# Layer mixing a gated recurrence with three-branch attention, then layer norm

A Trainium2 kernel in Tile, and a series of changes to it. Each change is traced through the code, then its result is given.

The kernel runs one layer over 512 tokens of width 1024: input projections, a gated recurrence per head (hgrn), attention with compressed, selected and window keys, two gated branch projections, and an output projection with layer norm. The wf and wbr weight tiles stream through the three-slot strm tags and split2 turns each into a high and a low float32r part, so a projected product is three matmuls accumulated in PSUM. Working tiles share the 67 slots of t2, small ones the 8 slots of sm, and PA, PS, PT and PO hand out two PSUM slots each. _Weave holds generator chains, and the projections from qb0 to the branches call weave.tick() between their matmuls, so steps of hgrn, keys, queries and attention are emitted among the projections. keep_in_program_order fixes the order of the matmuls, transposes, DMAs, table-set preloads and a few vector instructions; everything else is ordered by the tracked reads and writes of tiles, by slot releases, by the order in which the code first writes the tiles of one tag and by the issue_after edges.

## The inputs

The reference program's inputs, by name, type and shape:

~~~text
x: float32 [1, 512, 1024]
w_in: float32 [1, 1024, 5912]
b_in: float32 [1, 5912]
pe_cmp_k: float32 [1, 32, 64]
w_cmp_k1: float32 [1, 2048, 128]
w_cmp_k2: float32 [1, 128, 64]
pe_cmp_v: float32 [1, 32, 64]
w_cmp_v1: float32 [1, 2048, 128]
w_cmp_v2: float32 [1, 128, 64]
hgrn_lb_logits: float32 [2, 512]
hgrn_norm_g: float32 [1, 512]
w_branch_a: float32 [1, 512, 1024]
w_branch_b: float32 [1, 512, 1024]
w_out: float32 [1, 1024, 1024]
ln_g: float32 [1, 1024]
ln_b: float32 [1, 1024]
~~~

## The kernel

This version passes the check below.

~~~python
from contextlib import ExitStack
import numpy as np
import concourse.bass as bass
import concourse.tile as tile
from concourse import mybir
from concourse._compat import with_exitstack
F32 = mybir.dt.float32
F32R = mybir.dt.float32r
I32 = mybir.dt.int32
AF = mybir.ActivationFunctionType
ALU = mybir.AluOpType
AX = mybir.AxisListType
S = 512
DM = 1024
P = 128
KT = DM // P
NEG = -1.0e30
ALPHA = 2.0 ** 0.25
EPS = 1e-5
C_Q, C_KV, C_G, C_ZA, C_QB, C_F, C_I, C_ZB, C_GA, C_GB = (
    0, 512, 1280, 1304, 1816, 2328, 2840, 3352, 3864, 4888)
C_END = 5912
_COLS = {"kcmp": C_KV, "vcmp": C_KV + 128, "kslc": C_KV + 256, "v0": C_KV + 384,
         "kwin": C_KV + 512, "v1": C_KV + 640}
for _n, _c, _k in (("qb", C_QB, 4), ("q", C_Q, 4), ("zb", C_ZB, 4), ("za", C_ZA, 4),
                   ("ga", C_GA, 8), ("gb", C_GB, 8)):
    _COLS.update({"%s%d" % (_n, _i): _c + 128 * _i for _i in range(_k)})
SEQ = "kcmp vcmp kslc kwin q0 q1 v zb0 q2 zb1 q3 zb2 zb3 za0 za1 za2 za3".split()
M_TILES = ("qb0 qb1 qb2 qb3 " + " ".join(SEQ).replace(" v ", " v0 v1 ") + " "
           "ga0 gb0 ga1 gb1 ga2 gb2 ga3 gb3 ga4 gb4 ga5 gb5 ga6 gb6 ga7 gb7").split()
M_INDEX = {n: i for i, n in enumerate(M_TILES)}
NB = 4 + len(M_TILES)
NV, PV = 256 + 24, 320
BRANCH = [("b", 0), ("b", 2), ("b", 4), ("a", 0), ("a", 2), ("b", 6), ("a", 4), ("a", 6)]
def _columns(name):
    c = np.arange(_COLS[name], _COLS[name] + 128)
    if name[0] == "q" and name[1] != "b" or name[:2] == "za":
        c = _COLS[name[:-1] + "0"] + 64 * int(name[-1]) + np.r_[0:64, 256:320]
    return c
O_LB = NB
O_NG = O_LB + 8
O_PEK = O_NG + 4
O_PEV = O_PEK + 16
O_END = O_PEV + 16
K_ID, K_TRI, K_CM, K_RV, K_SM, K_COS, K_SIN, K_MASK, K_END = (
    0, 128, 256, 384, 388, 900, 1412, 1924, 2436)
D = dict(h0=8, h2=4, h3=6, h4=2, h5=8, h6=5, n0=3, n1=2, n2=10, c0=1, c1=6, c2=7, c3=7,
         r0=5, p0=5, p1=13, a0=1, a1=3, a2=1, a3=1, a4=1, a5=1, s0=14, s1=21, s2=0, s3=3)
class _Weave:
    def __init__(self):
        self.now, self.runs = 0, []
    def start(self, chain, delay=0):
        self.runs.append([chain, self.now + delay])
    def tick(self):
        for run in list(self.runs):
            if run[1] <= self.now:
                wait = next(run[0], None)
                if wait is None:
                    self.runs.remove(run)
                else:
                    run[1] = self.now + wait
        self.now += 1
    def drain(self):
        while self.runs:
            self.tick()
@with_exitstack
def layer_kernel(ctx: ExitStack, tc: tile.TileContext, xT, xn, w0, wi, wf, wv, small, brow, consts,
                 w1, w2, wbr, wout, lng, lnb, out):
    nc = tc.nc
    V, A, G = nc.vector, nc.scalar, nc.gpsimd
    class T:
        @staticmethod
        def matmul(*a, **k):
            return tc.keep_in_program_order(nc.tensor.matmul(*a, **k))
        @staticmethod
        def transpose(*a, **k):
            return tc.keep_in_program_order(nc.tensor.transpose(*a, **k))
    def dma(o, i):
        tc.keep_in_program_order(nc.sync.dma_start(o, i))
    cst = ctx.enter_context(tc.tile_pool(name="cst", bufs=1))
    strm = ctx.enter_context(tc.tile_pool(name="strm", bufs=3))
    t2 = ctx.enter_context(tc.tile_pool(name="t2", bufs=67))
    sm = ctx.enter_context(tc.tile_pool(name="sm", bufs=8))
    pa = ctx.enter_context(tc.tile_pool(name="pa", bufs=2, space=bass.MemoryType.PSUM))
    pss = ctx.enter_context(tc.tile_pool(name="pss", bufs=2, space=bass.MemoryType.PSUM))
    pst = ctx.enter_context(tc.tile_pool(name="pst", bufs=2, space=bass.MemoryType.PSUM))
    pso = ctx.enter_context(tc.tile_pool(name="pso", bufs=2, space=bass.MemoryType.PSUM))
    def T2(n=512, dt=F32):
        return t2.tile([P, n], dt, name="t2", tag="t2")
    def SM(n, name):
        return sm.tile([P, n], F32, name="sm_" + name, tag="sm")
    def PA():
        return pa.tile([P, 512], F32, name="pa", tag="pa")
    def PS():
        return pss.tile([P, 512], F32, name="pss", tag="pss")
    def PT():
        return pst.tile([P, 512], F32, name="pst", tag="pst")
    def PO():
        return pso.tile([P, 512], F32, name="pso", tag="pso")
    def dma_act(o, i):
        tc.keep_in_program_order(A.dma_start(o, i))
    def act_set(name):
        return tc.keep_in_program_order(A.preload_act_table_set(name)).ins
    def split2(src, dst_hi, dst_lo):
        A.copy(dst_hi, src)
        V.tensor_tensor(dst_lo, src, dst_hi.bitcast(F32), ALU.subtract)
    first = T2(), T2()
    halves = slice(0, 256), slice(256, 512)
    for n in halves:
        dma(first[0][:, n], xT[:, 0, n])
        dma_act(first[1][:, n], w0[0][:, n])
    act_set("sigmoid_and_others")
    zero = T2(128)
    V.memset(zero, 0.0)
    warm = PO()
    for _ in range(7):
        T.matmul(warm[:, 0:128], zero, zero, start=True, stop=True)
    sml = cst.tile([P, O_END], F32, name="sml")
    con = cst.tile([P, K_SM], F32, name="con")
    xh, xl = [], []
    fps = [PO(), PO(), PS(), PS()]
    for kt in range(KT):
        xr, wr = first if kt == 0 else (T2(), T2())
        if kt:
            dma(xr, xT[:, kt])
            dma(wr, w0[kt])
        if kt == 4:
            dma(sml, small)
        h, l, wh, wl = T2(dt=F32R), T2(dt=F32R), T2(dt=F32R), T2(dt=F32R)
        xh.append(h)
        xl.append(l)
        if kt == 0:
            for n in halves:
                A.copy(h[:, n], xr[:, n])
                tc.keep_in_program_order(V.tensor_copy(wh[:, n], wr[:, n]))
                tc.keep_in_program_order(V.tensor_tensor(l[:, n], xr[:, n], h[:, n].bitcast(F32), ALU.subtract))
                tc.keep_in_program_order(V.tensor_tensor(wl[:, n], wr[:, n], wh[:, n].bitcast(F32), ALU.subtract))
            for i, j in ((0, 0), (1, 0), (0, 1), (1, 1)):
                for a, b in ((wh, h), (wh, l), (wl, h)):
                    for m in (2 * j, 2 * j + 1):
                        T.matmul(fps[m][:, halves[i]], a[:, 128 * m:128 * m + 128], b[:, halves[i]],
                                 start=i == 0 and a is wh and b is h, stop=False)
            continue
        A.copy(h, xr)
        V.tensor_copy(wh, wr)
        V.tensor_tensor(l, xr, h.bitcast(F32), ALU.subtract)
        V.tensor_tensor(wl, wr, wh.bitcast(F32), ALU.subtract)
        for a, b in ((wh, h), (wh, l), (wl, h)):
            for m in range(4):
                T.matmul(fps[m], a[:, 128 * m:128 * m + 128], b, start=False,
                         stop=kt == KT - 1 and a is wl)
    order = M_TILES + ["br%s%d" % b for b in BRANCH]
    raws, parts = {}, {}
    def load(i):
        if i < len(order) and i not in raws:
            raws[i] = strm.tile([P, 1024], F32, name="wraw", tag="wraw")
            dma(raws[i], wf[i] if i < len(M_TILES) else wbr[i - len(M_TILES)])
    def split(i):
        if i < len(order) and i not in parts:
            hi = strm.tile([P, 1024], F32R, name="whi", tag="whi")
            lo = strm.tile([P, 1024], F32R, name="wlo", tag="wlo")
            split2(raws[i], hi, lo)
            parts[i] = hi, lo
    for i in range(3):
        load(i)
    smask, cosT, sinT, amask = [T2() for _ in range(4)]
    dma(con, consts[:, 0:K_SM])
    for i, t in enumerate((smask, cosT, sinT, amask)):
        dma(t, consts[:, K_SM + 512 * i:K_SM + 512 * i + 512])
    ident = con[:, K_ID:K_ID + 128]
    tri = con[:, K_TRI:K_TRI + 128].bitcast(I32)
    cmask = con[:, K_CM:K_CM + 128].rearrange("p (i n) -> p i n", n=32)
    rvalid = con[:, K_RV:K_RV + 4]
    def bias(m):
        return sml[:, m:m + 1]
    ones = cst.tile([P, 32], F32, name="ones")
    G.memset(ones, 1.0 / 128.0)
    hbias = cst.tile([P, NB], F32, name="hbias")
    epst = cst.tile([P, 1], F32, name="epst")
    G.memset(epst, EPS)
    V.tensor_scalar(hbias, sml[:, 0:NB], 0.5, None, ALU.mult)
    attn_sb = [T2() for _ in range(4)]
    for t in attn_sb:
        G.memset(t, 0.0)
    kcB = cst.tile([P, 64], F32, name="kcB")
    vv = cst.tile([P, 4, 2, 256], F32R, name="vv")
    asum = cst.tile([P, 4, 512], F32, name="asum")
    vcB = cst.tile([P, 4, 128], F32, name="vcB")
    G.memset(kcB, 0.0)
    G.memset(vcB, 0.0)
    split(0)
    sig_f = []
    for m in range(4):
        s = T2()
        A.activation(s, fps[m], AF.Sigmoid, bias=bias(m))
        sig_f.append(s)
    split(1)
    weave = _Weave()
    def proj(name):
        i = M_INDEX[name]
        load(i + 3)
        split(i + 2)
        hi, lo = parts[i]
        ps = PA()
        for kt in range(KT):
            if kt % 2 == 0:
                weave.tick()
            c = slice(128 * kt, 128 * kt + 128)
            T.matmul(ps, hi[:, c], xh[kt], start=kt == 0, stop=False)
            T.matmul(ps, hi[:, c], xl[kt], start=False, stop=False)
            T.matmul(ps, lo[:, c], xh[kt], start=False, stop=kt == KT - 1)
        return ps, 4 + i
    def proj_i(tt):
        c = slice(128 * tt, 128 * tt + 128)
        ps = PA()
        for kt in range(KT):
            if kt % 2 == 0:
                weave.tick()
            T.matmul(ps, xh[kt][:, c], wis[kt][0], start=kt == 0, stop=False)
            T.matmul(ps, xh[kt][:, c], wis[kt][1], start=False, stop=False)
            T.matmul(ps, xl[kt][:, c], wis[kt][0], start=False, stop=kt == KT - 1)
        v = T2()
        tc.keep_in_program_order(V.tensor_tensor(v, ps, bri, ALU.add))
        vi.append(v)
    vtail = []
    def split_vtail():
        for k in range(2):
            raw, hi, lo = T2(NV), T2(NV, F32R), T2(NV, F32R)
            dma(raw, wv[k])
            split2(raw, hi, lo)
            vtail.append((hi, lo))
    def proj_v():
        i = M_INDEX["v0"]
        load(i + 3)
        split(i + 2)
        load(i + 4)
        for tt in range(4):
            c = slice(128 * tt, 128 * tt + 128)
            ps = PA()
            for kt in range(KT):
                if kt % 4 == 0:
                    weave.tick()
                if kt < 6:
                    n = slice(PV * (kt % 3), PV * (kt % 3) + NV)
                    hi, lo = (t[:, n] for t in parts[i + kt // 3])
                else:
                    hi, lo = vtail[kt - 6]
                T.matmul(ps[:, 0:NV], xh[kt][:, c], hi, start=kt == 0, stop=False)
                T.matmul(ps[:, 0:NV], xh[kt][:, c], lo, start=False, stop=False)
                T.matmul(ps[:, 0:NV], xl[kt][:, c], hi, start=False, stop=kt == KT - 1)
            v = T2(NV)
            tc.keep_in_program_order(V.tensor_tensor(v, ps[:, 0:NV], brv, ALU.add))
            vd = vv[:, tt].rearrange("p b (g c) -> p b g c", c=64)
            v4 = v[:, 0:256].rearrange("p (b g c) -> p b g c", b=2, c=64)
            split2(v4, vd[:, :, 0:4:3], vd[:, :, 1:3])
            G.tensor_copy(gat[:, tt], v[:, 256:NV])
            vts.append(vv[:, tt])
        gates()
        split(i + 3)
    def silu_tile(name):
        ps, m = proj(name)
        s, dst = T2(), T2()
        A.activation(s, ps, AF.Sigmoid, bias=bias(m))
        V.scalar_tensor_tensor(dst, ps, bias(m), s, ALU.add, ALU.mult)
        return dst
    def evac(name):
        ps, m = proj(name)
        r = T2()
        A.activation(r, ps, AF.Identity, bias=bias(m))
        return r
    def chunks(ap):
        return ap.rearrange("p (t c s) -> p t c s", c=2, s=64)
    def transpose4(src, n=4):
        ps = PT()
        for j in range(n):
            T.transpose(ps[:, 128 * j:128 * j + 128], src[:, 128 * j:128 * j + 128], ident)
        return ps
    lbt = cst.tile([P, 8], F32, name="lbt")
    lb, oml = lbt[:, 0:4], lbt[:, 4:8]
    def lower_bounds():
        l0, l1 = sml[:, O_LB:O_LB + 4], sml[:, O_LB + 4:O_LB + 8]
        lmx, lex = SM(4, "lmx"), SM(8, "lex")
        V.tensor_tensor(lmx, l0, l1, ALU.max)
        V.tensor_tensor(lex[:, 0:4], l0, lmx, ALU.subtract)
        V.tensor_tensor(lex[:, 4:8], l1, lmx, ALU.subtract)
        A.activation(lex, lex, AF.Exp)
        V.tensor_tensor(lmx, lex[:, 0:4], lex[:, 4:8], ALU.add)
        V.reciprocal(lmx, lmx)
        V.tensor_tensor(lb, lex[:, 0:4], lmx, ALU.mult)
        V.tensor_scalar(oml, lb, -1.0, 1.0, ALU.mult, ALU.add)
    ob = [None] * 4
    klf, osq, exps, zs = {}, {}, [], {}
    ngh = cst.tile([P, 4], F32, name="ngh")
    V.tensor_scalar(ngh, sml[:, O_NG:O_NG + 4], 0.5, None, ALU.mult)
    def hgrn(h):
        k, lf = klf[h]
        b = T2()
        V.tensor_tensor_scan(b, smask, lf, 0.0, ALU.mult, ALU.add)
        bc, kc, qc = chunks(b), chunks(k), chunks(qs[h])
        bl = bc[:, :, :, 63]
        cm = SM(16, "cm").rearrange("p (w t c) -> p w t c", w=2, c=2)
        V.memset(cm[:, 0, :, 1], 0.0)
        V.tensor_copy(cm[:, 0, :, 0], bl[:, :, 0])
        V.tensor_tensor(cm[:, 1, :, 0], bl[:, :, 0], bl[:, :, 1], ALU.add)
        V.tensor_copy(cm[:, 1, :, 1], bl[:, :, 1])
        eb, e1, e2 = T2(), T2(), T2()
        for w, e in ((1, e2), (0, e1)):
            V.tensor_tensor(chunks(e), cm[:, w].unsqueeze(3).to_broadcast([P, 4, 2, 64]), bc, ALU.subtract)
        yield D["h2"]
        A.activation(e2, e2, AF.Exp)
        A.activation(e1, e1, AF.Exp)
        A.activation(eb, b, AF.Exp)
        ke = T2(256)
        kev = ke.rearrange("p (t s) -> p t s", s=64)
        A.activation(kev, bc[:, :, 0], AF.Exp, scale=-1.0)
        dlab = SM(4, "dlab")
        A.activation(dlab, cm[:, 1, :, 0], AF.Exp)
        V.tensor_tensor(e2, e2, k, ALU.mult)
        yield D["h3"]
        V.tensor_tensor(e1, e1, k, ALU.mult)
        qeM, qeo = T2(), T2(256)
        ebc, qmc = chunks(eb), chunks(qeM)
        qov = qeo.rearrange("p (t s) -> p t s", s=64)
        V.tensor_tensor(qov, qc[:, :, 1], ebc[:, :, 1], ALU.mult)
        V.tensor_tensor(kev, kev, kc[:, :, 0], ALU.mult)
        V.tensor_tensor(qmc[:, :, 0], qc[:, :, 0], ebc[:, :, 0], ALU.mult)
        V.tensor_tensor(qmc[:, :, 1], qov, ebc[:, :, 0, 63:64].to_broadcast([P, 4, 64]), ALU.mult)
        yield D["h4"]
        kMT = T2()
        ps = transpose4(e2, 3)
        A.copy(kMT[:, 0:384], ps[:, 0:384])
        pst_ = PS()
        for u in range(2):
            T.matmul(chunks(pst_)[:, 2 * u:2 * u + 2, 0], ke[:, 128 * u:128 * u + 128],
                     qmc[:, 2 * u:2 * u + 2, 0], start=True, stop=True)
        for t in range(4):
            T.matmul(pst_[:, 128 * t + 64:128 * t + 128], e1[:, 128 * t:128 * t + 128],
                     qeo[:, 64 * t:64 * t + 64], start=True, stop=True)
        at = attn_sb[h]
        for v in range(2):
            V.copy_predicated(chunks(at[0:64])[:, v:4:2, 0],
                              tri[0:64, 0:64].unsqueeze(1).to_broadcast([64, 2, 64]),
                              chunks(pst_[64 * v:64 * v + 64])[:, v:4:2, 0])
        V.copy_predicated(chunks(at)[:, :, 1], tri[:, 64:128].unsqueeze(1).to_broadcast([P, 4, 64]),
                          chunks(pst_)[:, :, 1])
        yield D["h5"]
        while len(vi) < 4:
            yield 1
        vt = [vi[t][:, 128 * h:128 * h + 128] for t in range(4)]
        pu = PS()
        for t in range(3):
            c = slice(128 * t, 128 * t + 128)
            T.matmul(pu[:, c], kMT[:, c], vt[t], start=True, stop=True)
        st = T2()
        V.tensor_copy(st[:, 0:128], pu[:, 0:128])
        for t in (1, 2):
            c = slice(128 * t, 128 * t + 128)
            V.scalar_tensor_tensor(st[:, c], st[:, 128 * t - 128:128 * t], dlab[:, t:t + 1], pu[:, c],
                                   ALU.mult, ALU.add)
        yield D["h6"]
        po = PO()
        for t in range(4):
            c = slice(128 * t, 128 * t + 128)
            T.matmul(po[:, c], vt[t], at[:, c], start=t == 0, stop=False)
        for t in range(1, 4):
            c = slice(128 * t, 128 * t + 128)
            T.matmul(po[:, c], st[:, 128 * t - 128:128 * t], qeM[:, c], start=False, stop=t == 3)
        o, sq = T2(), T2()
        A.activation(sq, po, AF.Square)
        A.copy(o, po)
        osq[h] = o, sq
    def hgrn_norm():
        while len(osq) < 4:
            yield 1
        yield D["n0"]
        pm = PS()
        for h in range(4):
            T.matmul(pm[32 * h:32 * h + 32], ones, osq[h][1], start=True, stop=True)
        rs = T2()
        V.tensor_scalar(rs, pm, EPS, None, ALU.add)
        yield D["n1"]
        nat = act_set("natural_log_exp_and_others")
        with tc.issue_after(nat):
            A.activation(rs, rs, AF.Ln)
            A.activation(rs, rs, AF.Exp, scale=-0.5)
        exps.append(act_set("exp_and_others"))
        rms = []
        for h in range(4):
            rms.append(T2())
            for b in range(4):
                dma(rms[h][32 * b:32 * b + 32], rs[32 * h:32 * h + 32])
            yield 3
        yield D["n2"] - 9
        for h in range(4):
            while "zb%d" % h not in zs:
                yield 1
            o = osq[h][0]
            G.tensor_tensor(o, o, rms[h], ALU.mult)
            yield 2
            V.scalar_tensor_tensor(o, o, ngh[:, h:h + 1], zs["zb%d" % h], ALU.mult, ALU.mult)
            ob[h] = T2(dt=F32R), T2(dt=F32R)
            split2(o, *ob[h])
            yield 1
    def cmp_hidden(a, de):
        tt = T2()
        for g in range(2):
            for r in range(2):
                dma(tt[64 * r:64 * r + 64, 256 * g:256 * g + 256],
                            de[64 * g:64 * g + 64, 256 * r:256 * r + 256])
        mv = [T2(), T2()]
        mvv = [t.rearrange("p (j g n) -> p j g n", j=8, g=2) for t in mv]
        for t in mvv:
            G.memset(t[:, :, :, 31], 0.0)
        yield D["c0"]
        pe = sml[:, (O_PEK, O_PEV)[a]:(O_PEK, O_PEV)[a] + 16]
        ttv = tt.rearrange("p (g n e) -> p g n e", g=2, e=8)
        for jh in range(2):
            V.tensor_tensor(mvv[jh][:, :, :, 0:31], ttv[:, :, jh:jh + 31].rearrange("p g n e -> p e g n"),
                            pe[:, 8 * jh:8 * jh + 8].unsqueeze(2).unsqueeze(3).to_broadcast([P, 8, 2, 31]),
                            ALU.add)
        mvs[a] = mv
    mvs, ready = [None, None], set()
    def cmp_kv():
        yield D["c1"]
        while None in mvs:
            yield 1
        hp = PS()
        for j in range(16):
            for a in range(2):
                T.matmul(hp[64 * a:64 * a + 64, 0:128], mvs[a][j // 8][:, 64 * (j % 8):64 * (j % 8) + 64],
                         w1s[a][j // 4][:, 128 * (j % 4):128 * (j % 4) + 128], start=j == 0, stop=j == 15)
            if j == 7:
                yield 1
        he, hs = T2(128), T2(128)
        A.activation(he, hp[:, 0:128], AF.Exp, scale=-1.0)
        V.tensor_scalar(he, he, 1.0, None, ALU.add)
        V.reciprocal(he, he)
        V.tensor_tensor(hs, hp[:, 0:128], he, ALU.mult)
        yield D["c2"]
        ps = PT()
        T.transpose(ps[:, 0:128], hs, ident)
        hT = T2()
        V.tensor_copy(hT[:, 0:64], ps[:, 0:64])
        V.tensor_copy(hT[:, 64:320].rearrange("p (g r n) -> p g r n", g=2, r=4),
                      ps[:, 64:128].rearrange("p (g n) -> p g n", g=2).unsqueeze(2).to_broadcast([P, 2, 4, 32]))
        yield D["c3"]
        ps = PT()
        T.matmul(ps[:, 0:64], w2s[:, 0:128], hT[:, 0:64], start=True, stop=False)
        for g in range(2):
            T.matmul(ps[:, 64 + 64 * g:128 + 64 * g], hT[:, 64 + 128 * g:192 + 128 * g], w2s[:, 128:192],
                     start=False, stop=g == 1)
        for g in range(2):
            V.tensor_copy(kcB[64 * g:64 * g + 64, 32 * g:32 * g + 32], ps[64 * g:64 * g + 64, 32 * g:32 * g + 32])
        for g in range(2):
            for m in range(4):
                r = 32 * (2 * (m % 2) + g)
                dst, src = vcB[r:r + 32, m, 64 * g:64 * g + 64], ps[r:r + 32, 64 + 64 * g:128 + 64 * g]
                if m % 2:
                    V.tensor_copy(dst, src)
                else:
                    A.copy(dst, src)
        ready.add("cmp")
    gat = cst.tile([P, 4, 24], F32, name="gat")
    gv = gat.rearrange("p i (h b) -> p i h b", b=3)
    def gates():
        gflat = gat.rearrange("p i c -> p (i c)")
        A.activation(gflat, gflat, AF.Exp, scale=-1.0)
        V.tensor_scalar(gflat, gflat, 1.0, 2.0, ALU.add, ALU.mult)
        V.reciprocal(gflat, gflat)
        V.tensor_tensor(gv[:, :, :, 0], gv[:, :, :, 0], rvalid.unsqueeze(2).to_broadcast([P, 4, 8]), ALU.mult)
        ready.add("gates")
    def rope(raw):
        rot, r = T2(), T2()
        for b in range(4):
            dma(rot[32 * b:32 * b + 32], raw[32 * (b ^ 1):32 * (b ^ 1) + 32])
        V.tensor_tensor(r, raw, cosT, ALU.mult)
        return r, rot
    KH = [cst.tile([P, 2, 512], F32R, name="kh%d" % g) for g in range(2)]
    KL = [cst.tile([P, 2, 512], F32R, name="kl%d" % g) for g in range(2)]
    def keys(br, raw):
        r, rot = rope(raw)
        yield D["r0"]
        V.tensor_tensor(rot, rot, sinT, ALU.mult)
        for g in range(2):
            kd = T2()
            gs = slice(64 * g, 64 * g + 64)
            for b in range(2):
                V.tensor_tensor(kd[64 * b:64 * b + 64], r[gs], rot[gs], ALU.add)
            split2(kd, KH[g][:, br], KL[g][:, br])
            yield 1
        ready.add("keys%d" % br)
    QAB = {}
    def queries(m, q):
        r, rot = rope(q)
        yield D["r0"]
        V.tensor_tensor(rot, rot, sinT, ALU.mult)
        V.tensor_tensor(r, r, rot, ALU.add)
        ta, tb = T2(dt=F32R), T2(dt=F32R)
        for t, a, b in ((ta, 0, 64), (tb, 64, 0)):
            A.copy(t[a:a + 64], r[a:a + 64])
            V.tensor_tensor(t[b:b + 64], r[a:a + 64], t[a:a + 64].bitcast(F32), ALU.subtract)
        QAB[m] = ta, tb
    PTc = {}
    def cmp_probs(c):
        while "cmp" not in ready:
            yield 1
        ps = PS()
        for m in range(2):
            for i in range(4):
                T.matmul(ps[:, 128 * i + 64 * m:128 * i + 64 * m + 64],
                         qraw[2 * c + m][:, 128 * i:128 * i + 128], kcB, start=True, stop=True)
            if m == 0:
                yield 1
        s = T2()
        s4 = s.rearrange("p (i h n) -> p i h n", i=4, n=32)
        s3 = s.rearrange("p (x n) -> p x n", n=32)
        mx = SM(16, "mx")
        V.tensor_tensor(s4, ps.rearrange("p (i h n) -> p i h n", i=4, n=32),
                        cmask.unsqueeze(2).to_broadcast([P, 4, 4, 32]), ALU.add)
        V.tensor_reduce(mx, s3, AX.X, ALU.max)
        V.tensor_tensor(s3, s3, mx.unsqueeze(2).to_broadcast([P, 16, 32]), ALU.subtract)
        A.activation(s, s, AF.Exp, scale=0.125)
        yield D["p0"]
        while "gates" not in ready:
            yield 1
        V.tensor_reduce(mx, s3, AX.X, ALU.add)
        V.reciprocal(mx, mx)
        for m in range(2):
            mxm = mx.rearrange("p (i m g) -> p i m g", i=4, m=2)[:, :, m]
            V.tensor_tensor(mxm, mxm, gv.rearrange("p i (g m) b -> p i g m b", g=2)[:, :, :, 2 * c + m, 0], ALU.mult)
        V.tensor_tensor(s3, s3, mx.unsqueeze(2).to_broadcast([P, 16, 32]), ALU.mult)
        yield D["p1"]
        ps = transpose4(s)
        PTc[c] = T2()
        A.copy(PTc[c], ps)
    units = [(i, brs) for i in range(3, -1, -1) for brs in (((0,), (1,)) if i >= 2 else ((0, 1),))]
    probs, pv_at = {}, [0]
    def attn_scores():
        while not {"keys0", "keys1", "gates"} <= ready or len(QAB) < 4:
            yield 1
        for u, (i, brs) in enumerate(units):
            while u - pv_at[0] > 1:
                yield 1
            n, nb = 128 * (i + 1), len(brs)
            for ab in range(2):
                mn, den = SM(4 * nb, "mn"), SM(4 * nb, "dn")
                ts = []
                for m in range(4):
                    qst = QAB[m][ab][:, 128 * i:128 * i + 128]
                    ps = PS()
                    if nb == 1:
                        dst, kk = ps[:, 0:n], (KH[ab][:, brs[0], 0:n], KL[ab][:, brs[0], 0:n])
                    else:
                        dst = ps[:, 0:2 * n].rearrange("p (b k) -> p b k", b=2)
                        kk = (KH[ab][:, :, 0:n], KL[ab][:, :, 0:n])
                    T.matmul(dst, qst, kk[0], start=True, stop=False)
                    T.matmul(dst, qst, kk[1], start=False, stop=True)
                    p = T2()
                    for x in range(nb):
                        c, k = slice(n * x, n * x + n), slice(nb * m + x, nb * m + x + 1)
                        V.tensor_tensor_reduce(out=p[:, c], in0=ps[:, c], in1=amask[:, 512 - n:512],
                                               op0=ALU.add, op1=ALU.min, scale=-0.125, scalar=3.0e38,
                                               accum_out=mn[:, k])
                        A.activation(p[:, c], p[:, c], AF.Exp, bias=mn[:, k], scale=-1.0, accum_out=den[:, k])
                    ts.append(p)
                    yield 1
                yield D["a0"]
                V.reciprocal(den, den)
                den3 = den.rearrange("p (m b) -> p m b", b=nb)
                V.tensor_tensor(den3, den3, gv[:, i, 4 * ab:4 * ab + 4, 1 + brs[0]:1 + brs[0] + nb], ALU.mult)
                for m in range(4):
                    for x in range(nb):
                        c, k = slice(n * x, n * x + n), slice(nb * m + x, nb * m + x + 1)
                        if m % 2:
                            A.mul(ts[m][:, c], ts[m][:, c], den[:, k])
                        else:
                            V.tensor_scalar(ts[m][:, c], ts[m][:, c], den[:, k], None, ALU.mult)
                probs[u, ab] = ts
    def attn_values():
        while len(PTc) < 2:
            yield 1
        for m in range(4):
            po = PO()
            T.matmul(po, vcB[:, m], PTc[m // 2], start=True, stop=True)
            A.copy(asum[:, m], po)
            yield 1
        acc = None
        for u, (i, brs) in enumerate(units):
            n, last = 128 * (i + 1), None
            while (u, 1) not in probs or len(vts) < 4:
                yield 1
            if brs[0] == 0:
                acc = PO(), PO()
                yield D["a1"]
            def products():
                x, j, pts = last
                for ab in range(2):
                    v = vts[j][:, brs[x], 128 * ab:128 * ab + 128]
                    for k in range(2):
                        T.matmul(acc[ab], v, pts[ab][k], start=brs[x] == 0 and j == 0 and k == 0,
                                 stop=brs[x] == 1 and j == i and k == 1)
            for x in range(len(brs)):
                for j in range(i + 1):
                    pts = []
                    for ab in range(2):
                        ps = PT()
                        for m in range(4):
                            T.transpose(ps[:, 128 * m:128 * m + 128],
                                        probs[u, ab][m][:, n * x + 128 * j:n * x + 128 * j + 128], ident)
                        t = T2(dt=F32R), T2(dt=F32R)
                        split2(ps, *t)
                        pts.append(t)
                        if ab == 0:
                            yield D["a2"]
                    if last:
                        products()
                    last = x, j, pts
                    yield D["a3"]
            pv_at[0] = u + 1
            yield D["a4"]
            products()
            if brs[-1] == 1:
                o = T2()
                for ab in range(2):
                    own, other = slice(64 * ab, 64 * ab + 64), slice(64 - 64 * ab, 128 - 64 * ab)
                    A.copy(o[own], acc[ab][other])
                    V.tensor_tensor(o[own], o[own], acc[ab][own], ALU.add)
                dst = asum[:, :, 128 * i:128 * i + 128]
                G.tensor_tensor(dst, dst, o.rearrange("p (m q) -> p m q", m=4), ALU.add)
        yield D["a5"]
        for m in range(4):
            while "za%d" % m not in zs:
                yield 1
            r = asum[:, m]
            V.tensor_tensor(r, r, zs["za%d" % m], ALU.mult)
            oa[m] = T2(dt=F32R), T2(dt=F32R)
            split2(r, *oa[m])
            yield 1
    oa = [None] * 4
    vi, vts, wis = [], [], []
    bri, brv = T2(), T2(NV)
    dma(bri, brow[:, 0:512].to_broadcast([P, 512]))
    dma(brv, brow[:, 512:512 + NV].to_broadcast([P, NV]))
    qs = []
    for m in range(4):
        for kt in (2 * m, 2 * m + 1):
            raw, hi, lo = T2(), T2(dt=F32R), T2(dt=F32R)
            dma(raw, wi[kt])
            split2(raw, hi, lo)
            wis.append((hi, lo))
        qs.append(silu_tile("qb%d" % m))
    w2s = T2(192)
    w1s = [[T2() for _ in range(4)] for _ in range(2)]
    dma(w2s, w2)
    for a in range(2):
        for j in range(4):
            dma(w1s[a][j], w1[a, :, 512 * j:512 * j + 512])
    nat = act_set("natural_log_exp_and_others")
    with tc.issue_after(nat):
        lower_bounds()
        for h in range(4):
            k, lf = T2(), T2()
            fg = sig_f[h]
            V.tensor_scalar(fg, fg, oml[:, h:h + 1], lb[:, h:h + 1], ALU.mult, ALU.add)
            V.tensor_scalar(k, fg, -1.0, 1.0, ALU.mult, ALU.add)
            A.activation(lf, fg, AF.Ln)
            klf[h] = k, lf
    exps.append(act_set("exp_and_others"))
    def cmp_tile(a, name):
        ps, m = proj(name)
        de = T2()
        A.activation(de.rearrange("p (r u) -> p r u", r=2), ps.rearrange("p (u r) -> p r u", r=2),
                     AF.Identity, bias=bias(m))
        weave.start(cmp_hidden(a, de))
    qraw = []
    def q_tile(m):
        qraw.append(evac("q%d" % m))
        weave.start(queries(m, qraw[m]))
    for t in range(4):
        weave.start(hgrn(t), D["h0"])
        proj_i(t)
    for name in SEQ:
        if name[1:] == "cmp":
            cmp_tile("kv".index(name[0]), name)
            if name[0] == "v":
                weave.start(cmp_kv())
            continue
        if name[0] == "k":
            weave.start(keys(int(name == "kwin"), evac(name)))
            continue
        if name[0] == "q":
            m = int(name[1])
            if m == 0:
                split_vtail()
            q_tile(m)
            if m == 1:
                weave.start(cmp_probs(0), D["s1"])
                weave.start(hgrn_norm(), D["s2"])
            if m == 3:
                weave.start(cmp_probs(1), D["s3"])
                weave.start(attn_scores(), D["s0"])
                weave.start(attn_values())
            continue
        if name == "v":
            proj_v()
            continue
        ps, m = proj(name)
        z, t = T2(), T2()
        A.activation(z, ps, AF.Identity, bias=bias(m))
        with tc.issue_after(exps[-1]):
            A.activation(t, ps, AF.Tanh, bias=hbias[:, m:m + 1], scale=0.5)
        V.scalar_tensor_tensor(z, t, 1.0, z, ALU.add, ALU.mult)
        zs[name] = z
    gm = {}
    for i in range(8):
        for c in "ab":
            name = "g%s%d" % (c, i)
            ps, m = proj(name)
            gm[name] = T2()
            with tc.issue_after(exps[-1]):
                A.activation(gm[name], ps, AF.Tanh, bias=hbias[:, m:m + 1], scale=0.5)
    wo, woraw = [], {}
    lg, lbn = [T2(), T2()], [T2(), T2()]
    def load_out(kt):
        if kt < 8:
            woraw[kt] = [T2(), T2()]
            for hf in range(2):
                dma(woraw[kt][hf], wout[kt, :, 512 * hf:512 * hf + 512])
    def minus_mean(src, scale=1.0):
        s = SM(2, "rsum")
        for hf in range(2):
            A.activation(src[hf], src[hf], AF.Identity, scale=scale, accum_out=s[:, hf:hf + 1])
        nm = SM(1, "nm")
        V.tensor_scalar(nm, s[:, 0:1], s[:, 1:2], -1.0 / DM, ALU.add, ALU.mult)
        return nm
    def split_out(kt):
        hl = [(T2(dt=F32R), T2(dt=F32R)) for _ in range(2)]
        nm = minus_mean(woraw[kt])
        for raw, (hi, lo) in zip(woraw[kt], hl):
            A.activation(hi, raw, AF.Identity, bias=nm)
            V.scalar_tensor_tensor(lo, raw, nm, hi.bitcast(F32), ALU.add, ALU.subtract)
        wo.append(hl)
    y, rb = [], {}
    for n, (mix, m0) in enumerate(BRANCH):
        i = len(M_TILES) + n
        load(i + 3)
        split(i + 2)
        load_out(n)
        hi, lo = parts[i]
        if mix == "a" and m0 == 0:
            weave.drain()
        for m in (m0, m0 + 1):
            ps = (PA, PS)[m % 2]()
            for kt in range(4):
                if kt % 2 == 0:
                    weave.tick()
                o4 = (oa if mix == "a" else ob)[kt]
                c = slice(512 * (m - m0) + 128 * kt, 512 * (m - m0) + 128 * kt + 128)
                T.matmul(ps, hi[:, c], o4[0], start=kt == 0, stop=False)
                T.matmul(ps, hi[:, c], o4[1], start=False, stop=False)
                T.matmul(ps, lo[:, c], o4[0], start=False, stop=kt == 3)
            r = T2()
            V.scalar_tensor_tensor(r, gm["g%s%d" % (mix, m)], 1.0, ps, ALU.add, ALU.mult)
            if mix == "b":
                rb[m] = r
            else:
                V.tensor_tensor(r, r, rb[m], ALU.add)
                hl = T2(dt=F32R), T2(dt=F32R)
                split2(r, *hl)
                y.append(hl)
        if n >= 2:
            split_out(n - 2)
    split_out(6)
    split_out(7)
    for hf in range(2):
        n = slice(512 * hf, 512 * hf + 512)
        dma(lg[hf], lng[:, n].to_broadcast([P, 512]))
        dma(lbn[hf], lnb[:, n].to_broadcast([P, 512]))
    nat = act_set("sqrt_and_others")
    res = [[T2(), T2()] for _ in range(4)]
    for tt in range(4):
        for hf in range(2):
            dma(res[tt][hf], xn[128 * tt:128 * tt + 128, 512 * hf:512 * hf + 512])
        nm = minus_mean(res[tt], ALPHA)
        for hf in range(2):
            A.activation(res[tt][hf], res[tt][hf], AF.Identity, bias=nm)
    for tt in range(4):
        c = slice(128 * tt, 128 * tt + 128)
        last = tt == 3
        cuts = [(0, 0, 512), (1, 0, 256), (1, 256, 512)] if last else [(0, 0, 512), (1, 0, 512)]
        bst = SM(6 * len(cuts), "bst")
        xr = res[tt]
        bank = (PT, PO, PA, PS)[tt]
        pso_ = [bank() for _ in cuts[:2]] + ([PT()] if last else [])
        seq = [(u, kt) for u in range(len(cuts)) for kt in range(8)]
        if tt == 0:
            seq = [(u, kt) for kt in range(8) for u in range(2)]
        for u, kt in seq:
            hf, a, b = cuts[u]
            hi, lo = wo[kt][hf]
            ps = pso_[u][:, 0:b - a]
            T.matmul(ps, y[kt][0][:, c], hi[:, a:b], start=kt == 0, stop=False)
            T.matmul(ps, y[kt][0][:, c], lo[:, a:b], start=False, stop=False)
            T.matmul(ps, y[kt][1][:, c], hi[:, a:b], start=False, stop=kt == 7)
            if kt == 7:
                V.scalar_tensor_tensor(xr[hf][:, a:b], ps, 0.5, xr[hf][:, a:b], ALU.mult, ALU.add)
                V.bn_stats(bst[:, 6 * u:6 * u + 6], xr[hf][:, a:b])
                if not (last and u == 2):
                    V.tensor_tensor(xr[hf][:, a:b], xr[hf][:, a:b], lg[hf][:, a:b], ALU.mult)
        ag = SM(2, "ag")
        V.bn_aggr(ag, bst[:, 0:6 * len(cuts)])
        rs = SM(1, "rs")
        with tc.issue_after(nat):
            A.activation(rs, ag[:, 1:2], AF.Sqrt, bias=epst)
        V.reciprocal(rs, rs)
        if last:
            V.tensor_tensor(xr[hf][:, a:b], xr[hf][:, a:b], lg[hf][:, a:b], ALU.mult)
        for hf in range(2):
            V.scalar_tensor_tensor(xr[hf], xr[hf], rs[:, 0:1], lbn[hf], ALU.mult, ALU.add)
            dma(out[c, 512 * hf:512 * hf + 512], xr[hf])
def _constants():
    c = np.zeros((128, K_END), np.float32)
    p = np.arange(128)
    c[:, K_ID:K_ID + 128] = np.eye(128)
    c[:, K_TRI:K_TRI + 128] = p[:, None] <= p[None, :]
    n = np.arange(32)
    for i in range(4):
        t = 128 * i + p
        c[:, K_CM + 32 * i:K_CM + 32 * i + 32] = np.where(
            (16 * n[None, :] + 31 <= t[:, None]) & (n[None, :] < 31), 0.0, NEG)
        c[:, K_RV + i] = t >= 31
    c[:, K_SM:K_SM + 512] = np.arange(512) % 64 != 0
    inv = (np.float32(10000.0) ** (-np.arange(0, 64, 2, dtype=np.float32) / np.float32(64))).astype(np.float32)
    ang = np.arange(512, dtype=np.float32)[None, :] * inv[p % 32][:, None]
    c[:, K_COS:K_COS + 512] = np.cos(ang)
    c[:, K_SIN:K_SIN + 512] = np.sin(ang) * np.where(p % 64 < 32, -1.0, 1.0)[:, None]
    c[:, K_MASK + 384:K_MASK + 512] = np.where(p[None, :] <= p[:, None], 0.0, NEG)
    return c
def kernel(**inputs):
    import concourse.bacc as _bacc
    from concourse.bass_utils import run_bass_kernel_spmd as _run
    a = {k: np.asarray(v) for k, v in inputs.items()}
    x, w, b = a["x"][0], a["w_in"][0], a["b_in"][0]
    f32 = np.float32
    xT = np.ascontiguousarray(x.T.reshape(8, 128, 512).transpose(1, 0, 2))
    w0 = np.ascontiguousarray(w[:, C_F:C_F + 512].reshape(8, 128, 512))
    wi = np.ascontiguousarray(w[:, C_I:C_I + 512].reshape(8, 128, 512))
    wf = np.zeros((len(M_TILES), 128, 8, 128), f32)
    small = np.zeros((128, O_END), f32)
    for m in range(4):
        small[:, m] = b[C_F + 128 * m:C_F + 128 * m + 128]
    for m, name in enumerate(M_TILES):
        c = _columns(name)
        wf[m] = w[:, c].reshape(8, 128, 128).transpose(1, 0, 2)
        small[:, 4 + m] = b[c]
    cv = np.r_[C_KV + 384:C_KV + 512, C_KV + 640:C_KV + 768, C_G:C_G + 24]
    wv = w[:, cv].reshape(8, 128, NV)
    for j in range(2):
        t = wf[M_INDEX["v%d" % j]].reshape(128, 1024)
        for k in range(3):
            t[:, PV * k:PV * k + NV] = wv[3 * j + k]
    brow = np.concatenate([b[C_I:C_I + 512], b[cv]])[None]
    lbl = a["hgrn_lb_logits"]
    for r in range(2):
        small[:, O_LB + 4 * r:O_LB + 4 * r + 4] = lbl[r].reshape(4, 128).T
    small[:, O_NG:O_NG + 4] = a["hgrn_norm_g"][0].reshape(4, 128).T
    for o, n in ((O_PEK, "pe_cmp_k"), (O_PEV, "pe_cmp_v")):
        small[:, o:o + 16] = a[n][0].reshape(16, 128).T
    w1 = np.stack([a[n][0].reshape(16, 128, 128).transpose(1, 0, 2).reshape(128, 2048)
                   for n in ("w_cmp_k1", "w_cmp_v1")])
    w2 = np.concatenate([a["w_cmp_k2"][0], a["w_cmp_k2"][0], a["w_cmp_v2"][0]], axis=1)
    wb = np.stack([a["w_branch_a"][0].reshape(2, 4, 64, 1024).transpose(1, 0, 2, 3).reshape(512, 1024),
                   a["w_branch_b"][0]]).reshape(2, 4, 128, 8, 128)
    wbr = np.stack([np.concatenate([wb["ab".index(c), :, :, m + j].transpose(1, 0, 2).reshape(128, 512)
                                    for j in range(2)], axis=1) for c, m in BRANCH])
    arrays_in = dict(
        xT=xT, xn=x, w0=w0, wi=wi,
        wf=wf.reshape(len(M_TILES), 128, 1024), wv=wv[6:], small=small, brow=brow, consts=_constants(),
        w1=w1, w2=w2, wbr=wbr, wout=a["w_out"][0].reshape(8, 128, 1024),
        lng=a["ln_g"][0:1], lnb=a["ln_b"][0:1])
    nc = _bacc.Bacc("TRN2", target_bir_lowering=False, num_devices=1)
    arrays, args = {}, []
    for name, v in arrays_in.items():
        v = np.ascontiguousarray(v)
        arrays["in_%s_dram" % name] = v
        args.append(nc.dram_tensor("in_%s_dram" % name, v.shape, mybir.dt.from_np(v.dtype),
                                   kind="ExternalInput").ap())
    args.append(nc.dram_tensor("out_0_dram", (S, DM), F32, kind="ExternalOutput").ap())
    with tile.TileContext(nc) as tc:
        layer_kernel(tc, *args)
    r = _run(nc, [arrays], core_ids=[0])
    return r.results[0]["out_0_dram"].reshape(1, S, DM)
~~~

## The check

Each version is built for the chip and then run in the instruction-level simulator with its race detector on. The run must end, and the outputs must be finite and agree with the reference within bounds. A version can fail by a data race (a PSUM bank conflict among them), a semaphore race, a deadlock, NaN or inf, wrong values, a read of memory that it has not written, or a refusal by the build. The simulator fills memory that was never written with NaN and refuses most reads of bytes that still belong to an earlier tile. Tile gives a tile its slot at its first write; tiles of one tag take their slots in the order in which the code first writes them, while other ready work may be reordered; a deadlock over slots is found when the kernel is built.

## Change 1, to the kernel above

~~~diff
--- before.py
+++ after.py
@@ -330,19 +330,19 @@
         ps = transpose4(e2, 3)
         A.copy(kMT[:, 0:384], ps[:, 0:384])
         pst_ = PS()
-        for u in range(2):
-            T.matmul(chunks(pst_)[:, 2 * u:2 * u + 2, 0], ke[:, 128 * u:128 * u + 128],
-                     qmc[:, 2 * u:2 * u + 2, 0], start=True, stop=True)
+        for t in range(4):
+            T.matmul(pst_[0:64, 128 * t:128 * t + 64], ke[:, 64 * t:64 * t + 64],
+                     qeM[:, 128 * t:128 * t + 64], start=True, stop=True)
         for t in range(4):
             T.matmul(pst_[:, 128 * t + 64:128 * t + 128], e1[:, 128 * t:128 * t + 128],
                      qeo[:, 64 * t:64 * t + 64], start=True, stop=True)
         at = attn_sb[h]
-        for v in range(2):
-            V.copy_predicated(chunks(at[0:64])[:, v:4:2, 0],
-                              tri[0:64, 0:64].unsqueeze(1).to_broadcast([64, 2, 64]),
-                              chunks(pst_[64 * v:64 * v + 64])[:, v:4:2, 0])
-        V.copy_predicated(chunks(at)[:, :, 1], tri[:, 64:128].unsqueeze(1).to_broadcast([P, 4, 64]),
-                          chunks(pst_)[:, :, 1])
+        V.copy_predicated(at[0:64].rearrange("p (t s) -> p t s", s=128),
+                          tri[0:64].unsqueeze(1).to_broadcast([64, 4, 128]),
+                          pst_[0:64].rearrange("p (t s) -> p t s", s=128))
+        V.copy_predicated(chunks(at[64:128])[:, :, 1],
+                          tri[64:128, 64:128].unsqueeze(1).to_broadcast([64, 4, 64]),
+                          chunks(pst_[64:128])[:, :, 1])
         yield D["h5"]
         while len(vi) < 4:
             yield 1
@@ -790,7 +790,7 @@
         cuts = [(0, 0, 512), (1, 0, 256), (1, 256, 512)] if last else [(0, 0, 512), (1, 0, 512)]
         bst = SM(6 * len(cuts), "bst")
         xr = res[tt]
-        bank = (PT, PO, PA, PS)[tt]
+        bank = (PA, PS)[tt % 2]
         pso_ = [bank() for _ in cuts[:2]] + ([PT()] if last else [])
         seq = [(u, kt) for u in range(len(cuts)) for kt in range(8)]
         if tt == 0:
~~~

The change computes the first-half score columns with four 64-row matmuls, folds three predicated copies per head into two, and rotates the output stage's accumulators between PA and PS. Two things are to be checked: whether the two V.copy_predicated calls move only cells of pst_ that a matmul wrote and tri admits, and whether each reused PA or PS slot is released without the in-order matmuls waiting in a cycle.

For each t the first loop writes `pst_[0:64, 128 * t:128 * t + 64]`, and the second writes columns 128t+64 to 128t+127 on all 128 rows. Only rows 64 to 127 of the first half-columns stay unwritten. The first `V.copy_predicated` reads `pst_[0:64]` over all 512 columns, which the two loops cover; `tri[0:64]` admits the triangle in columns 0 to 63 and everything in columns 64 to 127. The second reads `chunks(pst_[64:128])[:, :, 1]`, written by the second loop. The rows of at that neither copy touches keep the zeros of `G.memset(t, 0.0)`.

PA and PS have two slots each. tt = 0 takes both PA slots, tt = 1 both PS slots, tt = 2 and tt = 3 take them again, and tt = 3 adds one PT. A slot is released by `V.scalar_tensor_tensor(xr[hf][:, a:b], ps, 0.5, ...)`, which needs the 24 matmuls of its own cut and a res tile prepared before the loop. Those matmuls stand ahead of the slot's next user in program order, so every wait points backwards and no circle forms.

Verdict: it passes the check.

Result: the version passed the check.

## Change 2, to the kernel above

~~~diff
--- before.py
+++ after.py
@@ -389,8 +389,7 @@
             rms.append(T2())
             for b in range(4):
                 dma(rms[h][32 * b:32 * b + 32], rs[32 * h:32 * h + 32])
-            yield 3
-        yield D["n2"] - 9
+        yield D["n2"]
         for h in range(4):
             while "zb%d" % h not in zs:
                 yield 1
@@ -445,10 +444,7 @@
                       ps[:, 64:128].rearrange("p (g n) -> p g n", g=2).unsqueeze(2).to_broadcast([P, 2, 4, 32]))
         yield D["c3"]
         ps = PT()
-        T.matmul(ps[:, 0:64], w2s[:, 0:128], hT[:, 0:64], start=True, stop=False)
-        for g in range(2):
-            T.matmul(ps[:, 64 + 64 * g:128 + 64 * g], hT[:, 64 + 128 * g:192 + 128 * g], w2s[:, 128:192],
-                     start=False, stop=g == 1)
+        T.matmul(ps[:, 0:64], w2s[:, 0:128], hT[:, 0:64], start=True, stop=True)
         for g in range(2):
             V.tensor_copy(kcB[64 * g:64 * g + 64, 32 * g:32 * g + 32], ps[64 * g:64 * g + 64, 32 * g:32 * g + 32])
         for g in range(2):
~~~

The change moves the per-head waits of hgrn_norm into one wait after its loop, and drops the two matmuls by w2s[:, 128:192] in cmp_kv, closing the remaining one with stop=True. Two things are to be checked: whether every column of ps that the copies into vcB read is written in that tile, and whether the products with rms in hgrn_norm still follow the loads that fill it.

In cmp_kv the last `ps = PT()` is now written by one matmul, into `ps[:, 0:64]`. The copies into kcB read columns 0 to 63, which it covers. The eight copies into vcB take `ps[r:r + 32, 64 + 64 * g:128 + 64 * g]`, columns 64 to 127 for g = 0 and 128 to 191 for g = 1. No instruction writes those columns in this tile.

The pst pool has two slots. The hgrn chains have already put `transpose4(e2, 3)` tiles of 384 columns through both, and the hs transpose of cmp_kv wrote columns 0 to 127 of one. Whichever slot ps receives, its columns 64 to 127 still carry bytes of an earlier transpose. A copy into vcB reads such bytes and is refused; a chip would put stale values into vcB.

In hgrn_norm the waits shrink from 12 + 1 ticks to 10, but all sixteen `dma(rms[h][32 * b:32 * b + 32], ...)` are still emitted before the products. `G.tensor_tensor(o, o, rms[h], ALU.mult)` depends on its four loads through the tile, so this place holds.

Verdict: it reads memory that it has not written, or goes out of bounds.

Result: the version read memory that it had not written, or went out of bounds.

~~~text
RuntimeError: Attempt to read data for psum tensor pst_1383 (id: 41) accessed memory that's potentially conflicting with
  - pst_1108 (line 97, id: 28)
~~~

## Change 3, to the kernel above

~~~diff
--- before.py
+++ after.py
@@ -43,7 +43,7 @@
 O_PEV = O_PEK + 16
 O_END = O_PEV + 16
 K_ID, K_TRI, K_CM, K_RV, K_SM, K_COS, K_SIN, K_MASK, K_END = (
-    0, 128, 256, 384, 388, 900, 1412, 1924, 2436)
+    0, 128, 384, 512, 516, 1028, 1540, 2052, 2564)
 D = dict(h0=8, h2=4, h3=6, h4=2, h5=8, h6=5, n0=3, n1=2, n2=10, c0=1, c1=6, c2=7, c3=7,
          r0=5, p0=5, p1=13, a0=1, a1=3, a2=1, a3=1, a4=1, a5=1, s0=14, s1=21, s2=0, s3=3)
 class _Weave:
@@ -168,7 +168,7 @@
     for i, t in enumerate((smask, cosT, sinT, amask)):
         dma(t, consts[:, K_SM + 512 * i:K_SM + 512 * i + 512])
     ident = con[:, K_ID:K_ID + 128]
-    tri = con[:, K_TRI:K_TRI + 128].bitcast(I32)
+    tri = con[:, K_TRI:K_TRI + 256].bitcast(I32).rearrange("p (v s) -> p v s", v=2)
     cmask = con[:, K_CM:K_CM + 128].rearrange("p (i n) -> p i n", n=32)
     rvalid = con[:, K_RV:K_RV + 4]
     def bias(m):
@@ -211,14 +211,14 @@
             T.matmul(ps, lo[:, c], xh[kt], start=False, stop=kt == KT - 1)
         return ps, 4 + i
     def proj_i(tt):
-        c = slice(128 * tt, 128 * tt + 128)
         ps = PA()
         for kt in range(KT):
             if kt % 2 == 0:
                 weave.tick()
-            T.matmul(ps, xh[kt][:, c], wis[kt][0], start=kt == 0, stop=False)
-            T.matmul(ps, xh[kt][:, c], wis[kt][1], start=False, stop=False)
-            T.matmul(ps, xl[kt][:, c], wis[kt][0], start=False, stop=kt == KT - 1)
+            h, l = pair(xh[kt], tt), pair(xl[kt], tt)
+            T.matmul(ps, h, wis[kt][0], start=kt == 0, stop=False)
+            T.matmul(ps, h, wis[kt][1], start=False, stop=False)
+            T.matmul(ps, l, wis[kt][0], start=False, stop=kt == KT - 1)
         v = T2()
         tc.keep_in_program_order(V.tensor_tensor(v, ps, bri, ALU.add))
         vi.append(v)
@@ -268,6 +268,8 @@
         r = T2()
         A.activation(r, ps, AF.Identity, bias=bias(m))
         return r
+    def pair(ap, t):
+        return chunks(ap)[:, t, ::-1] if t % 2 else chunks(ap)[:, t]
     def chunks(ap):
         return ap.rearrange("p (t c s) -> p t c s", c=2, s=64)
     def transpose4(src, n=4):
@@ -327,7 +329,9 @@
         V.tensor_tensor(qmc[:, :, 1], qov, ebc[:, :, 0, 63:64].to_broadcast([P, 4, 64]), ALU.mult)
         yield D["h4"]
         kMT = T2()
-        ps = transpose4(e2, 3)
+        ps = PT()
+        for t in range(3):
+            T.transpose(ps[:, 128 * t:128 * t + 128], pair(e2, t), ident)
         A.copy(kMT[:, 0:384], ps[:, 0:384])
         pst_ = PS()
         for u in range(2):
~~~

The change widens the tri region to two 128-column halves, and reverses the two 64-token chunks of odd tiles through pair in proj_i and in the e2 transposes. Two things are to be checked: whether the three-dimensional tri fits the slices, broadcasts and values the V.copy_predicated calls need, and whether vi, kMT and at agree on the key order of odd tiles in the matmuls that contract them.

tri becomes a [P, 2, 128] view, while hgrn still takes `tri[0:64, 0:64]` and `tri[:, 64:128]`, whose second index now runs over an axis of 2. pair swaps the chunks of odd tiles in vi and kMT, but e1 and ke feed at unswapped, so `vt[t]` and `at[:, c]` disagree for odd t. Both are faults, but they lie in hgrn, whose first chain starts `D["h0"]` = 8 ticks after `weave.start`.

proj_i comes sooner. proj_i(0) makes four ticks, and its `chunks(ap)[:, t]` is two runs of 64 at step 64, which merge into one run of 128. proj_i(1) makes a fifth tick and issues `T.matmul(ps, h, wis[kt][0], start=kt == 0, stop=False)` with h from `chunks(ap)[:, t, ::-1]`: two blocks at step -64, each 64 elements at step 1. These cannot merge, so h keeps two free dimensions.

A stationary operand must be a [K, M] pattern with one free dimension, so tracing stops at this call. The 512 bytes added to con overfill SBUF as well, but pools receive their space only after the body.

Verdict: the build refuses it.

Result: the version was refused by the build.

~~~text
AssertionError: matmul: the stationary operand (lhsT) lowers to [[512, 128], [-64, 2], [1, 64]], which must be a [K, M] pattern with exactly one free dimension (got 3 dims including the partition dim); slice or rearrange lhsT so its free dims merge (the compiler back end: "RHS AP can only have one free dimension")
  line 894, in kernel: layer_kernel(tc, *args)
  line 685, in layer_kernel: proj_i(t)
  line 219, in proj_i: T.matmul(ps, h, wis[kt][0], start=kt == 0, stop=False)
  line 74, in matmul: return tc.keep_in_program_order(nc.tensor.matmul(*a, **k))
~~~

## Change 4, to the kernel above

~~~diff
--- before.py
+++ after.py
@@ -43,7 +43,7 @@
 O_PEV = O_PEK + 16
 O_END = O_PEV + 16
 K_ID, K_TRI, K_CM, K_RV, K_SM, K_COS, K_SIN, K_MASK, K_END = (
-    0, 128, 256, 384, 388, 900, 1412, 1924, 2436)
+    0, 128, 384, 512, 516, 1028, 1540, 2052, 2564)
 D = dict(h0=8, h2=4, h3=6, h4=2, h5=8, h6=5, n0=3, n1=2, n2=10, c0=1, c1=6, c2=7, c3=7,
          r0=5, p0=5, p1=13, a0=1, a1=3, a2=1, a3=1, a4=1, a5=1, s0=14, s1=21, s2=0, s3=3)
 class _Weave:
@@ -168,7 +168,7 @@
     for i, t in enumerate((smask, cosT, sinT, amask)):
         dma(t, consts[:, K_SM + 512 * i:K_SM + 512 * i + 512])
     ident = con[:, K_ID:K_ID + 128]
-    tri = con[:, K_TRI:K_TRI + 128].bitcast(I32)
+    tri = con[:, K_TRI:K_TRI + 256].bitcast(I32).rearrange("p (v s) -> p v s", v=2)
     cmask = con[:, K_CM:K_CM + 128].rearrange("p (i n) -> p i n", n=32)
     rvalid = con[:, K_RV:K_RV + 4]
     def bias(m):
@@ -220,7 +220,11 @@
             T.matmul(ps, xh[kt][:, c], wis[kt][1], start=False, stop=False)
             T.matmul(ps, xl[kt][:, c], wis[kt][0], start=False, stop=kt == KT - 1)
         v = T2()
-        tc.keep_in_program_order(V.tensor_tensor(v, ps, bri, ALU.add))
+        if tt % 2:
+            for a, b in ((0, 64), (64, 0)):
+                tc.keep_in_program_order(V.tensor_tensor(v[a:a + 64], ps[b:b + 64], bri[b:b + 64], ALU.add))
+        else:
+            tc.keep_in_program_order(V.tensor_tensor(v, ps, bri, ALU.add))
         vi.append(v)
     vtail = []
     def split_vtail():
@@ -267,6 +271,12 @@
         ps, m = proj(name)
         r = T2()
         A.activation(r, ps, AF.Identity, bias=bias(m))
+        return r
+    def decayed(e, k):
+        r = T2()
+        for v in range(2):
+            rv, ev, kv = (t.rearrange("p (u v c s) -> p v u c s", u=2, v=2, c=2)[:, v] for t in (r, e, k))
+            V.tensor_tensor(rv[:, :, ::-1] if v else rv, ev, kv, ALU.mult)
         return r
     def chunks(ap):
         return ap.rearrange("p (t c s) -> p t c s", c=2, s=64)
@@ -315,9 +325,9 @@
         A.activation(kev, bc[:, :, 0], AF.Exp, scale=-1.0)
         dlab = SM(4, "dlab")
         A.activation(dlab, cm[:, 1, :, 0], AF.Exp)
-        V.tensor_tensor(e2, e2, k, ALU.mult)
+        k2 = decayed(e2, k)
         yield D["h3"]
-        V.tensor_tensor(e1, e1, k, ALU.mult)
+        k1 = decayed(e1, k)
         qeM, qeo = T2(), T2(256)
         ebc, qmc = chunks(eb), chunks(qeM)
         qov = qeo.rearrange("p (t s) -> p t s", s=64)
@@ -327,22 +337,19 @@
         V.tensor_tensor(qmc[:, :, 1], qov, ebc[:, :, 0, 63:64].to_broadcast([P, 4, 64]), ALU.mult)
         yield D["h4"]
         kMT = T2()
-        ps = transpose4(e2, 3)
+        ps = transpose4(k2, 3)
         A.copy(kMT[:, 0:384], ps[:, 0:384])
         pst_ = PS()
         for u in range(2):
             T.matmul(chunks(pst_)[:, 2 * u:2 * u + 2, 0], ke[:, 128 * u:128 * u + 128],
                      qmc[:, 2 * u:2 * u + 2, 0], start=True, stop=True)
         for t in range(4):
-            T.matmul(pst_[:, 128 * t + 64:128 * t + 128], e1[:, 128 * t:128 * t + 128],
+            T.matmul(pst_[:, 128 * t + 64:128 * t + 128], k1[:, 128 * t:128 * t + 128],
                      qeo[:, 64 * t:64 * t + 64], start=True, stop=True)
         at = attn_sb[h]
-        for v in range(2):
-            V.copy_predicated(chunks(at[0:64])[:, v:4:2, 0],
-                              tri[0:64, 0:64].unsqueeze(1).to_broadcast([64, 2, 64]),
-                              chunks(pst_[64 * v:64 * v + 64])[:, v:4:2, 0])
-        V.copy_predicated(chunks(at)[:, :, 1], tri[:, 64:128].unsqueeze(1).to_broadcast([P, 4, 64]),
-                          chunks(pst_)[:, :, 1])
+        V.copy_predicated(at.rearrange("p (u v s) -> p u v s", u=2, v=2),
+                          tri.unsqueeze(1).to_broadcast([P, 2, 2, 128]),
+                          pst_.rearrange("p (u v s) -> p u v s", u=2, v=2))
         yield D["h5"]
         while len(vi) < 4:
             yield 1
@@ -822,7 +829,9 @@
     c = np.zeros((128, K_END), np.float32)
     p = np.arange(128)
     c[:, K_ID:K_ID + 128] = np.eye(128)
-    c[:, K_TRI:K_TRI + 128] = p[:, None] <= p[None, :]
+    for v in range(2):
+        key = p ^ 64 if v else p
+        c[:, K_TRI + 128 * v:K_TRI + 128 * v + 128] = key[:, None] <= p[None, :]
     n = np.arange(32)
     for i in range(4):
         t = 128 * i + p
~~~

The change stores odd tiles' keys and values with their 64-token chunks swapped, through proj_i and decayed, and merges three predicated copies into one under a two-half tri mask. Two things are to be checked: whether v, k2, k1, both parts of pst_ and tri share one row order for each tile, and whether con's added 128 columns fit in SBUF beside t2's 67 slots and the other pools.

For odd tiles proj_i fills `v[a:a + 64]` from `ps[b:b + 64]`, so chunk 1 lies in rows 0 to 63. decayed writes `rv[:, :, ::-1]` when v is 1, which gives k2 and k1 the same order. `ke[:, 128 * u:128 * u + 128]` puts chunk 0 of tile 2u in rows 0 to 63 and chunk 0 of tile 2u+1 in rows 64 to 127. The second half of tri uses `key = p ^ 64`, which admits those rows and masks the cross products. One row order holds throughout.

con is `[P, K_SM]` with K_SM = 516: 2064 bytes per partition, padded to 2080. The other cst tiles take 36224, so cst needs 38304. strm has three tags of three 4096-byte slots, 36864, and t2 has 67 × 2048 = 137216. Together these are 212384 bytes.

The Trainium skill, "SBUF — State Buffer", leaves 224 − 16 = 208 KiB per partition, 212992 bytes, so at most 608 remain. sm needs eight slots of its widest tile, 18 floats padded to 96 bytes: 768. The pool does not fit.

Verdict: the build refuses it.

Result: the version was refused by the build.

~~~text
ValueError: Not enough space for pool "sm" with 0.75 kb per partition, max_allocated=0 in MemoryType.SB. There was 0.4375 kb per partition left
  Pool allocated at kernel.py:83
  line 899, in kernel: layer_kernel(tc, *args)
~~~

## Change 5, to the kernel above

~~~diff
--- before.py
+++ after.py
@@ -45,7 +45,7 @@
 K_ID, K_TRI, K_CM, K_RV, K_SM, K_COS, K_SIN, K_MASK, K_END = (
     0, 128, 256, 384, 388, 900, 1412, 1924, 2436)
 D = dict(h0=8, h2=4, h3=6, h4=2, h5=8, h6=5, n0=3, n1=2, n2=10, c0=1, c1=6, c2=7, c3=7,
-         r0=5, p0=5, p1=13, a0=1, a1=3, a2=1, a3=1, a4=1, a5=1, s0=14, s1=21, s2=0, s3=3)
+         r0=5, p0=4, p1=11, p2=2, b0=1, a0=1, a1=1, a2=1, a3=1, a4=2, a5=1, s0=17, s2=0, s3=1)
 class _Weave:
     def __init__(self):
         self.now, self.runs = 0, []
@@ -182,7 +182,7 @@
     attn_sb = [T2() for _ in range(4)]
     for t in attn_sb:
         G.memset(t, 0.0)
-    kcB = cst.tile([P, 64], F32, name="kcB")
+    kcB = cst.tile([P, 32], F32, name="kcB")
     vv = cst.tile([P, 4, 2, 256], F32R, name="vv")
     asum = cst.tile([P, 4, 512], F32, name="asum")
     vcB = cst.tile([P, 4, 128], F32, name="vcB")
@@ -330,9 +330,9 @@
         ps = transpose4(e2, 3)
         A.copy(kMT[:, 0:384], ps[:, 0:384])
         pst_ = PS()
-        for u in range(2):
-            T.matmul(chunks(pst_)[:, 2 * u:2 * u + 2, 0], ke[:, 128 * u:128 * u + 128],
-                     qmc[:, 2 * u:2 * u + 2, 0], start=True, stop=True)
+        for t in range(4):
+            T.matmul(pst_[0:64, 128 * t:128 * t + 64], ke[:, 64 * t:64 * t + 64],
+                     qeM[:, 128 * t:128 * t + 64], start=True, stop=True)
         for t in range(4):
             T.matmul(pst_[:, 128 * t + 64:128 * t + 128], e1[:, 128 * t:128 * t + 128],
                      qeo[:, 64 * t:64 * t + 64], start=True, stop=True)
@@ -419,7 +419,7 @@
                             pe[:, 8 * jh:8 * jh + 8].unsqueeze(2).unsqueeze(3).to_broadcast([P, 8, 2, 31]),
                             ALU.add)
         mvs[a] = mv
-    mvs, ready = [None, None], set()
+    mvs, ready, vcp = [None, None], set(), []
     def cmp_kv():
         yield D["c1"]
         while None in mvs:
@@ -450,7 +450,7 @@
             T.matmul(ps[:, 64 + 64 * g:128 + 64 * g], hT[:, 64 + 128 * g:192 + 128 * g], w2s[:, 128:192],
                      start=False, stop=g == 1)
         for g in range(2):
-            V.tensor_copy(kcB[64 * g:64 * g + 64, 32 * g:32 * g + 32], ps[64 * g:64 * g + 64, 32 * g:32 * g + 32])
+            V.tensor_copy(kcB[64 * g:64 * g + 64], ps[64 * g:64 * g + 64, 32 * g:32 * g + 32])
         for g in range(2):
             for m in range(4):
                 r = 32 * (2 * (m % 2) + g)
@@ -460,6 +460,9 @@
                 else:
                     A.copy(dst, src)
         ready.add("cmp")
+        yield 2
+        vcp.extend((T2(dt=F32R), T2(dt=F32R)))
+        split2(vcB.rearrange("p m d -> p (m d)"), *vcp)
     gat = cst.tile([P, 4, 24], F32, name="gat")
     gv = gat.rearrange("p i (h b) -> p i h b", b=3)
     def gates():
@@ -501,22 +504,31 @@
             V.tensor_tensor(t[b:b + 64], r[a:a + 64], t[a:a + 64].bitcast(F32), ALU.subtract)
         QAB[m] = ta, tb
     PTc = {}
-    def cmp_probs(c):
+    def cmp_scores():
         while "cmp" not in ready:
             yield 1
-        ps = PS()
-        for m in range(2):
-            for i in range(4):
-                T.matmul(ps[:, 128 * i + 64 * m:128 * i + 64 * m + 64],
-                         qraw[2 * c + m][:, 128 * i:128 * i + 128], kcB, start=True, stop=True)
-            if m == 0:
-                yield 1
-        s = T2()
-        s4 = s.rearrange("p (i h n) -> p i h n", i=4, n=32)
+        pg = PS(), PS()
+        for m in range(4):
+            for g in range(2):
+                gs = slice(64 * g, 64 * g + 64)
+                T.matmul(pg[g][32 * m:32 * m + 32], kcB[gs], qraw[m][gs], start=True, stop=True)
+        sT = T2(), T2()
+        A.copy(sT[0], pg[0])
+        V.tensor_copy(sT[1], pg[1])
+        yield D["p2"]
+        ss = T2(), T2()
+        s6 = [s.rearrange("p (i m g n) -> p g i m n", i=4, m=2, g=2) for s in ss]
+        for g in range(2):
+            ps = transpose4(sT[g])
+            p4 = ps.rearrange("p (i c m n) -> p c i m n", i=4, c=2, m=2)
+            for c in range(2):
+                V.tensor_tensor(s6[c][:, g], p4[:, c], cmask.unsqueeze(2).to_broadcast([P, 4, 2, 32]), ALU.add)
+            yield 1
+        for c in range(2):
+            weave.start(cmp_probs(c, ss[c]), 2 * c)
+    def cmp_probs(c, s):
         s3 = s.rearrange("p (x n) -> p x n", n=32)
         mx = SM(16, "mx")
-        V.tensor_tensor(s4, ps.rearrange("p (i h n) -> p i h n", i=4, n=32),
-                        cmask.unsqueeze(2).to_broadcast([P, 4, 4, 32]), ALU.add)
         V.tensor_reduce(mx, s3, AX.X, ALU.max)
         V.tensor_tensor(s3, s3, mx.unsqueeze(2).to_broadcast([P, 16, 32]), ALU.subtract)
         A.activation(s, s, AF.Exp, scale=0.125)
@@ -531,8 +543,8 @@
         V.tensor_tensor(s3, s3, mx.unsqueeze(2).to_broadcast([P, 16, 32]), ALU.mult)
         yield D["p1"]
         ps = transpose4(s)
-        PTc[c] = T2()
-        A.copy(PTc[c], ps)
+        PTc[c] = T2(dt=F32R), T2(dt=F32R)
+        split2(ps, *PTc[c])
     units = [(i, brs) for i in range(3, -1, -1) for brs in (((0,), (1,)) if i >= 2 else ((0, 1),))]
     probs, pv_at = {}, [0]
     def attn_scores():
@@ -579,9 +591,13 @@
     def attn_values():
         while len(PTc) < 2:
             yield 1
+        yield D["b0"]
         for m in range(4):
             po = PO()
-            T.matmul(po, vcB[:, m], PTc[m // 2], start=True, stop=True)
+            hi, lo = (t[:, 128 * m:128 * m + 128] for t in vcp)
+            T.matmul(po, hi, PTc[m // 2][0], start=True, stop=False)
+            T.matmul(po, hi, PTc[m // 2][1], start=False, stop=False)
+            T.matmul(po, lo, PTc[m // 2][0], start=False, stop=True)
             A.copy(asum[:, m], po)
             yield 1
         acc = None
@@ -694,10 +710,9 @@
                 split_vtail()
             q_tile(m)
             if m == 1:
-                weave.start(cmp_probs(0), D["s1"])
                 weave.start(hgrn_norm(), D["s2"])
             if m == 3:
-                weave.start(cmp_probs(1), D["s3"])
+                weave.start(cmp_scores(), D["s3"])
                 weave.start(attn_scores(), D["s0"])
                 weave.start(attn_values())
             continue
~~~

The change computes compressed scores transposed with a 32-column kcB, splits vcB and PTc into high and low parts, retunes delays, and makes hgrn's first-half score matmuls 64 rows each. Two things are to be checked: whether every row of pst_ that the V.copy_predicated calls read is written by a matmul, and whether vcp holds both parts before attn_values reads it.

The first score loop of hgrn now writes `pst_[0:64, 128 * t:128 * t + 64]`; the second writes all rows, but only columns 128t+64 to 128t+127. The predicated copies keep their old form. With v = 1 the source is `chunks(pst_[64 * v:64 * v + 64])[:, v:4:2, 0]`: rows 64 to 127, columns 128 to 191 and 384 to 447. No matmul writes those cells in this tile.

pss has two slots, first held by `fps[2]` and `fps[3]`, whose projections fill 128 rows and 512 columns. hgrn(0) is the first chain to call `PS()` after them, so the unwritten cells of pst_ still belong to one of those tiles, and the read is refused. A chip would take old sums into at and miss the odd tiles' scores, now in rows 0 to 63.

vcp is in order. cmp_kv extends and splits it 2 ticks after `ready.add("cmp")`, while PTc[1] needs the waits p2, p0 and p1, 2 + 4 + 11 ticks, after cmp_scores sees that flag, and attn_values reads vcp only once both PTc entries exist.

Verdict: it reads memory that it has not written, or goes out of bounds.

Result: the version read memory that it had not written, or went out of bounds.

~~~text
RuntimeError: Attempt to read data for psum tensor pss_821 (id: 17) accessed memory that's potentially conflicting with
  - pss_100 (line 95, id: 4)
~~~
